# A change to a kernel

A Trainium2 kernel in raw Bass. Each change is traced through the code before it is run; then its result is given, and at the end why.

## The inputs

From the reference program:

~~~python
D_MODEL = 2048
BATCH = 1
SEQ = 256
DEPTH = 2
CHUNK = 64
N_MIXERS = 2
Q_BLOCK = 128
MLA_HEADS = 16
QK_NOPE = 128
QK_ROPE = 64
V_HEAD = 128
Q_LORA = 512
KV_LORA = 512
ROPE_THETA = 10000.0
MLA_QK = QK_NOPE + QK_ROPE
MLA_WIDTH = MLA_HEADS * V_HEAD
MLA_IN = Q_LORA + KV_LORA + QK_ROPE + MLA_WIDTH
ML_HEADS = 8
ML_QK = 128
ML_V = 256
ML_QK_WIDTH = ML_HEADS * ML_QK
ML_WIDTH = ML_HEADS * ML_V
CONV_W = 4
ML_IN = 2 * ML_QK_WIDTH + 2 * ML_WIDTH + 2 * ML_HEADS + ML_WIDTH
ALPHA = (2 * DEPTH) ** 0.25
BETA = (8 * DEPTH) ** -0.25
EPS = 1e-6
DEPTH_2 = 1
HEAD_DIM = 128
N_HEADS_A = D_MODEL // 256
N_KV_A = max(1, N_HEADS_A // 4)
N_HEADS_B = D_MODEL // 256
GRID_W = 64
NA_ROWS = 8
NA_COLS = 16
ROPE_AXIS_DIM = HEAD_DIM // 2
D_FF = -(-(8 * D_MODEL) // (3 * 256)) * 256
NORM_EPS = 1e-6
D_IN = sum(IN_SPLITS)
_drawn_inputs = setup_inputs
def setup_inputs(seed=0):
    out = dict(first_inputs(seed))
    for name, value in second_inputs(seed + 1).items():
        if name != "x":
            out[name + "_2"] = value
    return out
def setup_inputs(seed=0):
    import zlib
    import numpy as np
    out = dict(_drawn_inputs(seed))
    spreads = {}
    factors = {'mla_q_norm': 8.0,
     'mla_kv_norm': 8.0,
     'ml_conv_b': 8.0,
     'ml_head_norm': 8.0,
     'b_ada_2': 3.21,
     'norm1_w_2': 8.0,
     'q_norm_w_2': 8.0,
     'k_norm_w_2': 8.0,
     'nat_rpb_2': 8.0,
     'norm2_w_2': 3.644}
    for name, (base, spread) in spreads.items():
        noise = np.random.default_rng([zlib.crc32(name.encode()), seed]).standard_normal(out[name].shape)
        drawn = base * np.exp(spread * noise) if base else spread * noise
        out[name] = __import__('jax').numpy.asarray(drawn.astype(out[name].dtype))
    for name, factor in factors.items():
        out[name] = (out[name] * factor).astype(out[name].dtype)
    return out
~~~

## The kernel

This version passes the check below. Parts that the changes do not touch are left out, as marked.

~~~python
from contextlib import ExitStack
import concourse.bass as bass
from concourse import mybir
import numpy as np
ALU = mybir.AluOpType
ACT = mybir.ActivationFunctionType
AX_X = mybir.AxisListType.X
F32 = mybir.dt.float32
F32R = mybir.dt.float32r
I32 = mybir.dt.int32
P = 128
SEQ = 256
TOK = SEQ // P
D = 2048
KD = D // P
COLS = 1024
HALF = 512
RING = 4
# ... lines 19 to 23 left out
ML_H, ML_QK, ML_V = 8, 128, 256
# ... lines 25 to 28 left out
PAD_ROWS = GRID_W - NA_COLS
HD_SCALE = float(HD) ** -0.5
# ... lines 31 to 37 stand in the diff
    PACK[_name] = (sum(n for _, n in PACK.values()), _n)
N_PACK = sum(n for _, n in PACK.values())
# ... lines 40 to 51 left out
B_MO = B_Z0 + 16
B_CONV = B_MO + 32
B_VOZ = B_CONV + 32
# ... lines 55 to 62 left out
B_FFN = B_WO + 32
B_DOWN = B_FFN + 16 * FFN_PASSES
# ... lines 65 to 71 stand in the diff
    "ada2@1:dve h2Ta:split5 ffn0:product1 h2Tb@0:split4 ffn1@0:product1").split() \
    + [f"ffn{i}:product1" for i in range(2, FFN_PASSES)] + ["down0:dve", "g2:act", "down1@1:dve"]
GROUP = {}
LAST_IN_GROUP = {}
FREED = {}
# ... lines 77 to 88 left out
    FREED[_name] = (_kind, _total[_kind])
# ... lines 90 to 98 left out
for _p in range(FFN_PASSES):
    LAST_BLOCK[f"ffn{_p}"] = B_FFN + 16 * (_p + 1)
BANKS_BEFORE = {_name: 4 * _n for _n, _name in enumerate(
    ("cT", "x1Ta", "x1Tb", "yTa", "yTb", "hTa", "hTb", "mTa", "mTb", "h2Ta", "h2Tb"))}
TURN_COUNT = {}
# ... lines 104 to 110 stand in the diff
for _p in range(1, 9):
    ADA_BESIDE[f"ffn{_p}"] = 8
# ... lines 113 to 133 left out
ADA_FIRST = {}
for _name, _n in ADA_BESIDE.items():
    ADA_FIRST[_name] = sum(ADA_BESIDE[_m] for _m in ADA_FIRST)
N_UNITS = sum(ADA_BESIDE.values()) // KD
def two_block_kernel(nc, positions, x, xT, pack, const, gate_b, qk_norm, rpbT, mla_w_in, mla_w_qb, mla_w_kvb,
# ... lines 139 to 142 left out
    with ExitStack() as ctx:
        def at(name, kb, shape, dt=F32):
            return nc.alloc_sbuf_tensor_at(name, shape, dt, offset=BASE + int(kb * K))
# ... lines 146 to 148 left out
        hi = at("hi", 16, [P, RING, COLS], F32R)
        lo = at("lo", 32, [P, RING, COLS], F32R)
        XH = at("XH", 48, [P, KD, SEQ], F32R)
        XL = at("XL", 64, [P, KD, SEQ], F32R)
# ... lines 153 to 178 left out
        rsum = at("rsum", 199.625, [P, 32])
        rinv = at("rinv", 199.75, [P, 32])
# ... lines 181 to 186 stand in the diff
        decay = at("decay", 192.5, [P, 2, 384])
        select = at("select", 195.5, [P, ML_H, P], F32R)
# ... lines 189 to 211 left out
        squares_turned = at("squares_turned", 156, [P, FFN_PASSES, COLS])
# ... lines 213 to 271 left out
        ps = ctx.enter_context(nc.psum_tensor("ps", [P, 8 * HALF], F32))
# ... lines 273 to 278 left out
        taps_done = sem("taps_done")
# ... lines 280 to 282 left out
        freed_sem = {"act": sem("act_freed"), "dve": sem("dve_freed"), "split": tile_split, "taps": taps_done,
# ... lines 284 to 288 left out
        s_dve, s_act = sem("s_dve"), sem("s_act")
        events = {}
        def ev(name):
            if name not in events:
                events[name] = sem("e_" + name)
            return events[name]
        A1 = {n: sem(f"mla_{n}") for n in ("scored", "maxed", "exped", "turned", "copied", "summed", "scaled", "backed",
                                           "hi", "lo")}
        A3 = {n: sem(f"blk_{n}") for n in ("scored", "maxed", "exped", "normed", "turned", "copied", "summed", "hi",
# ... lines 298 to 307 left out
        M2 = {n: sem(f"ml_{n}") for n in ("prep", "prepc", "st", "bc", "arg", "exp", "w", "pv", "h", "sq", "y",
                                          "hi")}
        def col(name, k):
            o = PACK[name][0] + k
# ... lines 312 to 319 stand in the diff
            return ev("first_half"), HALVES.index(name) + 1
        def three_of(name):
            return ev("three_quarters"), THREES.index(name) + 1
# ... lines 323 to 326 left out
        def grp(name):
            return GROUP[name] * 4 * HALF
        def row0_at(q):
            return grp("lo1") + 2 * q * HALF
        def T(name, tok, w=COLS):
# ... lines 332 to 343 left out
        COPIES = {"ada1a": P, "ada1": P // 2, "ada2": P // 2}
        def columns(name, n):
            o = grp(name) + KD * n * COPIES[name]
            return ps[:, o:o + KD * COPIES[name]].rearrange("p (k c) -> p k c", k=KD)[:, :, 0]
        x_starts = (0, 2, 4, 8, 12, KD)
# ... lines 349 to 357 stand in the diff
            return ps[:, g:g + 4 * HALF].rearrange("p (t c n) -> p t c n", t=TOK, c=2)
        block = ctx.enter_context(nc.Block())
        @block.sync
        def _(sp):
            def rows(w, k):
                return w[bass.ds(k * P, P), :] if not isinstance(k, int) else w[k * P:(k + 1) * P, :]
            def stream(n0, nb, source):
                first = 0
                if n0 == 0:
                    for j in range(RING):
                        dst, src = source(j, j)
                        if j == 0:
                            sp.dma_start(dst[:, HALF:COLS], src[:, HALF:COLS]).then_inc(w_landed[j], 16)
                        else:
                            sp.dma_start(dst, src).then_inc(w_landed[j], 16)
# ... lines 373 to 375 left out
                    for j in range(RING, nb):
                        if j % RING == 0:
                            load_x(j // RING + 1)
                        dst, src = source(j, j % RING)
                        sp.wait_ge(lo_ready, j - RING + 1)
                        sp.dma_start(dst, src).then_inc(w_landed[j % RING], 16)
                    return
                with sp.Fori(first, nb // RING) as g:
                    for j in range(RING):
                        dst, src = source(RING * g + j, j)
                        sp.wait_ge(lo_ready, n0 + RING * g + j - RING + 1)
                        sp.dma_start(dst, src).then_inc(w_landed[j], 16)
# ... lines 388 to 413 left out
            def load(name, dst, src):
                sp.dma_start(dst, src).then_inc(ev(name), 16)
# ... lines 416 to 418 left out
            def blocks(n0, nb, w, c0, beside):
# ... lines 420 to 430 left out
            def first_rows(b):
                if b == 4:
                    sp.wait_ge(block_done, B_CONV)
# ... lines 434 to 498 left out
        def _(pool):
            def load(name, dst, src):
                pool.dma_start(dst, src).then_inc(ev(name), 16)
# ... lines 502 to 506 left out
            def ada_units(u0, u1):
                def four(u, g, wait):
                    for j in range(RING):
                        if wait:
                            pool.wait_ge(ada_used, 16 * u + (RING * g + (j - RING + 1)))
                        pool.dma_start(ada_raw[:, j, :],
                                       w_ada[0][bass.ds((RING * g + j) * P, P), bass.ds(u * HALF, HALF)]) \
                            .then_inc(ada_landed[j], 16)
                if u0 == 0:
                    four(0, 0, False)
                    with pool.Fori(1, KD // RING) as g:
                        four(0, g, True)
                    u0 = 1
                with pool.Fori(u0, u1) as u:
                    with pool.Fori(0, KD // RING) as g:
                        four(u, g, True)
                ada_sent[0] = 16 * u1
            ada_sent = [0]
            def ada_to(m1):
                for m in range(ada_sent[0], min(m1, 16 * N_UNITS)):
                    u, k = divmod(m, KD)
                    if m >= RING:
                        pool.wait_ge(ada_used, m - RING + 1)
# ... lines 530 to 541 stand in the diff
                    pool.dma_start(dst[32 * c:32 * c + 32, :].rearrange("p (a n) -> p a n", a=4), part) \
                        .then_inc(rows_moved, 16)
            def init_acc(acc, b0, n, zeroed):
# ... lines 545 to 547 left out
                pool.dma_start(acc[0:1, :], b_ada[0:1, b0:b0 + n]).then_inc(bias_landed, 16)
# ... lines 549 to 555 left out
                load("gate_bias", gate_bias[32 * half:32 * half + 8, :], gate_b[8 * half:8 * half + 8, :])
            pool.wait_ge(block_done, 8)
# ... lines 558 to 564 stand in the diff
                     ml_w_in[0][4 * q * P:4 * (q + 1) * P, 6144:6160].rearrange("(k p) n -> p k n", p=P))
# ... lines 566 to 573 stand in the diff
            for half in range(2):
                load("padded", padded[half, PAD_ROWS:PAD_ROWS + REL_C, :].rearrange("j (h i) -> j h i", h=N_A),
                     rpbT[:, :, 5 - half:5 - half + REL_R])
# ... lines 577 to 584 stand in the diff
            pool.wait_ge(ev("padded"), 96)
            for qc in range(GRID_W):
# ... lines 587 to 589 left out
            ada_units(12, 20)
# ... lines 591 to 599 left out
        def _(act):
# ... lines 601 to 605 left out
            def hi_block(n, j, count):
# ... lines 607 to 609 left out
                nc.scalar.copy(hi[:, j, :], raw[:, j, :]).then_inc(hi_ready, 1)
# ... lines 611 to 618 left out
            def rest(n0, nb, g0=1):
                c0 = landed(n0, 0)
                with act.Fori(g0, nb // RING) as g:
                    for j in range(RING):
                        hi_block(RING * g + (n0 + j), j, 16 * g + c0)
            def rest_blocks(n0, b0, b1, before=lambda b: None):
                for b in range(b0, b1):
                    before(b)
                    hi_block(n0 + b, b % RING, landed(n0 + b, b % RING))
            def turn(name):
                act.wait_ge(*complete(name))
                return grp(name)
            def bank_turned(name, n):
                act.wait_ge(tiles_turned, BANKS_BEFORE[name] + n + 1)
            def each_tok(name, dst, func=None, scale=1.0, width=COLS, src=lambda ap: ap, first=None):
# ... lines 634 to 643 left out
                ins.then_inc(freed_sem["act"], 1)
            def whole(name, dst, scale=1.0, width=4 * HALF):
                g = turn(name)
                src = ps[:, g:g + width]
                (nc.scalar.mul(dst, src, scale) if scale != 1.0 else nc.scalar.copy(dst, src)) \
                    .then_inc(freed_sem["act"], 1)
# ... lines 650 to 667 left out
            def gate_hi(dst, units):
                act.wait_ge(ada_used, 16 * units)
                for q in range(2):
                    cols_ = slice(q * COLS, (q + 1) * COLS)
                    nc.scalar.copy(dst[:, cols_], acc_g[:, cols_]).then_inc(ev("gate_hi"), 1)
# ... lines 673 to 715 left out
            def key_rope_before(b):
                if b == 9:
                    act.wait_ge(*complete("kr"))
                    nc.scalar.copy(krf[:, :], ps[:, grp("kr"):grp("kr") + SEQ]).then_inc(freed_sem["act"], 1)
# ... lines 720 to 726 left out
            ins.then_inc(freed_sem["act"], 1)
# ... lines 728 to 760 left out
            def mla_copy(h):
# ... lines 762 to 764 left out
                nc.scalar.copy(probT[:, :], ps[:, mla_turned:mla_turned + 3 * P]).then_inc(A1["copied"], 1)
            def mla_hi(h):
                act.wait_ge(A1["backed"], h + 1)
                nc.scalar.copy(YH[:, mla_head(h), :], ps[:, mla_back:mla_back + SEQ]).then_inc(A1["hi"], 1)
# ... lines 769 to 771 left out
            for k in range(24):
# ... lines 773 to 776 left out
                if k == 7:
                    act.wait_ge(*half_of("z0"))
                    nc.scalar.copy(z_tok[:, 0, 0:COLS], T("z0", 0)).then_inc(ev("z0_freed0"), 1)
                if k == 8:
                    act.wait_ge(*complete("z0"))
                    nc.scalar.copy(z_tok[:, 1, 0:COLS], T("z0", 1)).then_inc(freed_sem["act"], 1)
# ... lines 783 to 788 left out
                if k == 9:
                    act.wait_ge(ev("z0_freed0"), 1)
                    act.wait_ge(freed_sem["act"], FREED["z0"][1])
# ... lines 792 to 811 left out
            turn("ada1a")
            nc.scalar.copy(mods[:, 0, :], columns("ada1a", 0)).then_inc(freed_sem["act"], 1)
            fourth(B_CONV)
            ln0 = ("x1_full", lambda k: col("ln_w0", k), lambda k: col("ln_b0", k))
            operand_part(("x1Ta", "x1Tb"), 0, *ln0)
            norm_first(1)
            rest_blocks(B_CONV, 4, 8)
# ... lines 819 to 846 stand in the diff
            first4(B_VOZ + 16)
            act.wait_ge(ev("neg_abs"), 1)
# ... lines 849 to 855 stand in the diff
            nc.scalar.copy(ge_parts[0:8, :], ge[:, :]).then_inc(ev("ge_hi"), 1)
            first4(B_VOZ + 32)
            v_out("mv1", 1)
            rest(B_VOZ + 32, 16)
            first4(B_VOZ + 48)
            each_tok("mo_0", lambda t: oz[:, t, 0:COLS], ACT.Sigmoid)
            rest(B_VOZ + 48, 16)
# ... lines 863 to 883 left out
            for name, k0, b0, b1 in (("yTa", 0, 3, 9), ("yTb", 8, 9, 16)):
                for k in range(0 if k0 else 2, 8):
# ... lines 886 to 888 left out
                    nc.scalar.mul(XH[:, k0 + k, :], ps[:, o:o + SEQ], col("head_norm", k0 + k)).then_inc(M2["hi"], 1)
# ... lines 890 to 903 left out
            def row_copy(q):
                cols_ = slice(q * COLS, (q + 1) * COLS)
                nc.scalar.copy(X[:, 0, cols_], ps[:, row0_at(q):row0_at(q) + COLS]).then_inc(ev("row_copied"), 1)
# ... lines 907 to 928 left out
            act.wait_ge(freed_sem["dve"], FREED["ada1"][1])
# ... lines 930 to 957 left out
            def blk_exps(p):
# ... lines 959 to 972 left out
                if p >= 2:
                    h = p - 2
                    H, _, hh = blk_head(h)
# ... lines 976 to 1025 left out
            scratch = lambda t, q: h_norm[:, t, q * COLS:(q + 1) * COLS]
# ... lines 1027 to 1037 left out
            def ffn_silu(p):
                g = turn(f"ffn{p}")
                if p:
                    act.wait_ge(*squares_of(f"ffn{p - 1}"))
                nc.scalar.activation(tmp[:, :].rearrange("p (t n) -> p t n", t=TOK), gate_up(g)[:, :, 0, :],
                                     ACT.Silu).then_inc(ev("ffn_silu"), 1)
            def ffn_hi(p):
                act.wait_ge(*rows_of(f"ffn{p}"))
# ... lines 1046 to 1088 left out
        def _(dve):
            own = [0]
            def mark(ins):
                own[0] += 1
                ins.then_inc(s_dve, 1)
                return own[0]
# ... lines 1095 to 1118 left out
            def rest(n0, nb, name=None, hooks=(), g0=1):
                if name not in ADA_BESIDE and not hooks:
                    with dve.Fori(g0, nb // RING) as g:
                        for j in range(RING):
                            lo_block(RING * g + (n0 + j), j)
                    return
                rest_blocks(n0, RING, nb, nb, name, hooks)
            def rest_blocks(n0, b0, b1, nb, name=None, hooks=(), before=lambda b: None, beside=None):
                name, start = beside or (name, 0)
                nb -= start
                count = ADA_BESIDE.get(name, 0)
                for b in range(b0, b1):
                    before(b)
                    lo_block(n0 + b, b % RING)
                    done = b - start - RING
                    for m in range(count * done // (nb - RING), count * (done + 1) // (nb - RING)):
                        ada_block((ADA_FIRST[name] + m) // KD, (ADA_FIRST[name] + m) % KD)
                    if done < len(hooks):
                        hooks[done]()
# ... lines 1138 to 1150 stand in the diff
            def rsqrt(n, scale, src, event=None, at=0):
                a, y, t = ra[:, at:at + n], ry[:, at:at + n], rt[:, at:at + n]
# ... lines 1153 to 1211 left out
            def residual(name, q, between=(skip,) * 3):
                turn(name)
                for tok in range(TOK):
# ... lines 1215 to 1219 left out
                    else:
                        free(ins)
                        dve.wait_ge(freed_sem["dve"], FREED[name][1])
# ... lines 1223 to 1227 left out
            def last_residual(name, tok):
# ... lines 1229 to 1237 left out
                else:
                    free(ins)
                    dve.wait_ge(freed_sem["dve"], FREED[name][1])
# ... lines 1241 to 1314 left out
            rest_blocks(B_C, 4, 16, 16, hooks=[skip] * 3 + [angle_table, angle_turns, lambda: angle_rests((0, 1)),
                                                            lambda: angle_rests((2, 3)), angle_quarter, angle_bounds, fold_table, skip,
                                                            key_lo],
                        before=lambda b: x_lo(b // RING + 1) if b % RING == 0 else None)
# ... lines 1319 to 1409 left out
            def mla_lo(h):
                dve.wait_ge(A1["hi"], h + 1)
                hd = mla_head(h)
                nc.vector.tensor_tensor(YL[:, hd, :], ps[:, mla_back:mla_back + SEQ], YH[:, hd, :].bitcast(F32),
                                        ALU.subtract).then_inc(A1["lo"], 1)
# ... lines 1415 to 1450 left out
            def quarter(name, tok, c, event):
                dve.wait_ge(*event)
                for cc in c:
# ... lines 1454 to 1457 left out
                    if tok == 1 and cc == 1:
                        free(ins)
                        dve.wait_ge(freed_sem["dve"], FREED[name][1])
# ... lines 1461 to 1481 left out
            def x1_rows(i):
                def do():
                    tok = i // 2
                    if i == 0:
                        dve.wait_ge(ev("rows0"), 64)
                        dve.wait_ge(*complete("x1Tb"))
# ... lines 1488 to 1495 left out
            rest_blocks(B_CONV, 4, 8, 16, "mlq")
            split_operand(1, "x1_full", B_CONV)
# ... lines 1498 to 1504 stand in the diff
                    k = b - 5
                    f = 8 * q + k
# ... lines 1507 to 1529 stand in the diff
            link(nc.vector.tensor_scalar(gf[:, :], ps[32:40, g:g + SEQ], gate_bias[32:40, :], None, ALU.add))
            mark(nc.vector.tensor_tensor(gi[:, :], ps[64:72, g:g + SEQ], gi[:, :], ALU.add))
            free(nc.vector.tensor_tensor(gf[:, :], ps[96:104, g:g + SEQ], gf[:, :], ALU.add))
            dve.wait_ge(freed_sem["dve"], FREED["gates"][1])
# ... lines 1534 to 1536 left out
            first4(B_VOZ + 16)
# ... lines 1538 to 1540 left out
            link(nc.vector.tensor_tensor_scan(gF[:, :], gM[:, :], gf[:, :], 0.0, ALU.mult, ALU.add))
            link(nc.vector.tensor_tensor(gi[:, :], gi[:, :], gF[:, :], ALU.subtract))
            link(nc.vector.tensor_tensor_scan(gM[:, :], gi[:, :], gi[:, :], 0.0, ALU.max, ALU.max))
# ... lines 1544 to 1550 stand in the diff
              .then_inc(ev("heads_ready"), 1)
            one, two = (ident[:, o:o + ML_H].unsqueeze(2).broadcast_to([P, ML_H, P]) for o in (0, 32))
            nc.vector.tensor_tensor(select[:, :, :], one, two, ALU.add).then_inc(ev("heads_ready"), 1)
            rest(B_VOZ + 32, 16, "mo_0")
            first4(B_VOZ + 48)
            rest(B_VOZ + 48, 16, "mo_1")
            first4(B_VOZ + 64)
            def gate_z(name, q):
                dve.wait_ge(freed_sem["act"], FREED[name][1])
# ... lines 1560 to 1632 left out
            def split_y(name, k0, ks):
                for k in ks:
# ... lines 1635 to 1637 left out
                    else:
                        dve.wait_ge(M2["hi"], k0 + (k | 1) - 1)
# ... lines 1640 to 1805 left out
            def blk_lo(h):
                H, L, hh = blk_head(h)
# ... lines 1808 to 1925 left out
            for p in range(FFN_PASSES):
                n0 = B_FFN + 16 * (p + 1)
                nb = 16 if p < FFN_PASSES - 1 else KF
# ... lines 1929 to 1939 left out
            dve.wait_ge(freed_sem["act"], FREED["g2"][1])
# ... lines 1941 to 1975 left out
        def _(pe):
            mm = nc.tensor.matmul
            def start(name):
                if LAST_IN_GROUP[name] is not None:
                    kind, n = FREED[LAST_IN_GROUP[name]]
                    pe.wait_ge(freed_sem[kind], n)
                return grp(name)
            def done(ins):
# ... lines 1984 to 1994 left out
            def token_major(name, n0, nb, H, L, need=None, width=COLS, per_block=1, blocks=None,
                            then=lambda b: None, half_done=False, first_free=None, second_free=None):
                b0, b1 = blocks or (0, nb)
                g = start(name) if b0 == 0 and first_free is None else grp(name)
                if first_free is not None:
                    pe.wait_ge(*first_free)
                for b in range(b0, b1 - RING if half_done else b1):
                    pe.wait_ge(lo_ready, n0 + b + 1)
                    for sub in range(per_block):
                        if need is not None:
                            pe.wait_ge(*need(b * per_block + sub))
                        for tok in range(TOK):
                            if first_free is not None and b == 0 and tok == 1:
                                start(name)
                                if second_free is not None:
                                    pe.wait_ge(*second_free)
                            ins = token_part(g, nb * per_block, H, L, b, tok, per_block, sub)
                    ins.then_inc(block_done, 1)
                    then(b)
                if half_done:
                    for b in range(b1 - RING, b1):
                        pe.wait_ge(lo_ready, n0 + b + 1)
                        if need is not None:
                            pe.wait_ge(*need(b))
                        ins = token_part(g, nb, H, L, b, 0)
                    ins.then_inc(ev("first_half"), 1)
                    if half_done == "quarters":
                        for b in range(b1 - RING, b1):
                            ins = token_part(g, nb, H, L, b, 1, cs=(0,))
                        ins.then_inc(ev("three_quarters"), 1)
                    for b in range(b1 - RING, b1):
                        token_part(g, nb, H, L, b, 1, cs=(1,) if half_done == "quarters" else None) \
                            .then_inc(block_done, 1)
            def feature_block(g, k, j, H, L, first, last):
                for m in range(8):
                    for w, x, lead in ((hi, H, True), (hi, L, False), (lo, H, False)):
                        o = g + m * SEQ
# ... lines 2032 to 2054 stand in the diff
                    feature_block(g, b, b % RING, lambda k: H[:, k, :], lambda k: L[:, k, :], b == 0, b == nb - 1)
                if nb > RING and blocks is None:
                    with pe.Fori(1, nb // RING) as gg:
                        for j in range(RING):
                            pe.wait_ge(lo_ready, RING * gg + (n0 + j + 1))
                            feature_block(g, RING * gg + j, j, lambda k: H[:, bass.ds(k, 1), :].rearrange(flat),
                                          lambda k: L[:, bass.ds(k, 1), :].rearrange(flat), False, True)
# ... lines 2062 to 2098 left out
            def first_block(g, b):
                for c in range(2):
                    for w, xs in ((hi, (XH, XL)), (lo, (XH,))):
                        if b == 0 and c == 0:
                            pe.wait_ge(ev("hi0_half" if w is hi else "lo0_half"), 1)
                        else:
                            pe.wait_ge(hi_ready if w is hi else lo_ready, b + 1)
                        for x in xs:
                            pe.wait_ge(ev("x_hi" if x is XH else "x_lo"), 1)
# ... lines 2108 to 2117 left out
            token_major("c", B_C, 16, XH, XL, lambda k: (ev("x_lo"), k // 2 + 1 if k < 4 else k // 4 + 2),
                        blocks=(2, 16))
            def key_rope_after(b):
                if b == 4:
                    small_linear("kr", ROPE, 1)
                if b == 7:
                    g = start("krt")
                    pe.wait_ge(ev("fold"), 1)
                    pe.wait_ge(freed_sem["act"], FREED["kr"][1])
# ... lines 2127 to 2146 left out
            def mla_scores(h):
                if h:
                    pe.wait_ge(A1["exped"], h)
                else:
                    pe.wait_ge(ev("krT_zero"), 2)
                    pe.wait_ge(freed_sem["act"], FREED["v1"][1])
                hd = mla_head(h)
                for blk, (o, nk) in enumerate(MLA_UNITS):
                    t = slice(blk * P, (blk + 1) * P)
                    dst = ps[:, mla_score + o:mla_score + o + nk]
                    mm(dst, qT[:, hd, t], kT[:, hd, 0:nk], start=(blk == 0), stop=False, skip_group_check=True)
                    ins = mm(dst, qrT[:, hd // 2, t], krT[:, hd % 2, 0:nk], start=False, stop=True,
                             skip_group_check=True)
# ... lines 2160 to 2178 left out
            def mla_backs(h):
                pe.wait_ge(A1["scaled"], h + 1)
                if h:
                    pe.wait_ge(A1["lo"], h)
# ... lines 2183 to 2205 left out
            def out_part(b, tok):
                if tok == 0:
                    pe.wait_ge(lo_ready, B_MO + b + 1)
                    pe.wait_ge(A1["lo"], b + 1)
                if b == 0 and tok == 0:
                    pe.wait_ge(ev("z0_freed0"), 1)
                if b == 0 and tok == 1:
                    pe.wait_ge(freed_sem["act"], FREED["z0"][1])
# ... lines 2214 to 2238 left out
            pe.wait_ge(A1["lo"], MLA_H)
# ... lines 2240 to 2250 left out
            start("x1Ta")
# ... lines 2252 to 2254 left out
            unread(grp("mlq"), 1)
            turn_first("x1Ta", X, x1_ready, first_token)
# ... lines 2257 to 2268 stand in the diff
            def prepare_heads():
                pe.wait_ge(freed_sem["act"], FREED["mo_1"][1])
# ... lines 2271 to 2278 left out
            def head_scores(h):
# ... lines 2280 to 2282 left out
                mm(ps[:, b:b + SEQ], select[:, h, :], ge_parts[:, :], start=True, stop=True,
                   skip_group_check=True).then_inc(M2["bc"], 1)
# ... lines 2285 to 2289 left out
                mm(ps[:, b + SEQ:b + SEQ + P], kk[:, P:SEQ], qq[:, P:SEQ], start=True, stop=True,
                   skip_group_check=True).then_inc(M2["st"], 1)
# ... lines 2292 to 2316 left out
            pe.wait_ge(M2["w"], ML_H)
# ... lines 2318 to 2327 left out
            def ada_row(name, src, count):
                g = start(name)
                pe.wait_ge(ev("gate_lo"), count)
                for n in range(4):
                    for part in (src, gate_lo):
                        ins = mm(ps[:, g + n * HALF:g + (n + 1) * HALF], ones[:, :].bitcast(F32R),
                                 part[:, n * HALF:(n + 1) * HALF], start=part is src, stop=part is gate_lo,
                                 skip_group_check=True)
# ... lines 2336 to 2338 left out
            for n in range(4):
                if n == 0:
                    pe.wait_ge(ev("x2_weighted0"), 1)
                if n == 2:
                    pe.wait_ge(freed_sem["dve"], FREED["lo1"][1])
                o = row0_at(n // 2) + n % 2 * HALF
                mm(ps[:, o:o + HALF], ident[:, :], row_b[:, n * HALF:(n + 1) * HALF], start=True, stop=False,
                   skip_group_check=True)
            for n in range(4):
# ... lines 2348 to 2351 left out
                ins = mm(ps[:, o:o + HALF], scale0[:, :], X[:, 0, n * HALF:(n + 1) * HALF], start=False, stop=True,
                         skip_group_check=True)
# ... lines 2354 to 2382 left out
            def blk_head_step(p):
# ... lines 2384 to 2394 left out
                if 2 <= p:
# ... lines 2396 to 2400 left out
                    for t in range(TOK):
                        v = vb_tok[:, t, h * HD:(h + 1) * HD] if h < N_A \
                            else kva_tok[:, t, N_KV + (h - N_A) // (N_A // N_KV), :]
                        ins = mm(ps[:, o:o + SEQ], v, probT2[:, t, :], start=(t == 0), stop=(t == TOK - 1),
                                 skip_group_check=True)
# ... lines 2406 to 2489 left out
    tok = np.arange(SEQ)
# ... lines 2491 to 2496 left out
def kernel(**inputs):
# ... lines 2498 to 2524 left out
    for n, (shape, dtype) in enumerate(_OUTS):
        aps.append(nc.dram_tensor(f"out_{n}_dram", shape, mybir.dt.from_np(np.dtype(dtype)),
                                  kind="ExternalOutput").ap())
# ... lines 2528 to 2530 left out
~~~

## The check

Each version is built for the chip and then run in the instruction-level simulator with its race detector on. The run must end, and the outputs must be finite and agree with the reference within bounds. A version can fail by a data race, a semaphore race, a deadlock, NaN or inf, wrong values, a read of memory that it has not written, or a refusal by the build. The simulator fills memory that was never written with NaN and refuses most reads of bytes that still belong to an earlier tile.

## Change 1, to the kernel above

~~~diff
--- before.py
+++ after.py
@@ -31,7 +31,7 @@
 D_FF = 5632
 KF = D_FF // P
 FFN_PASSES = D_FF // HALF
-REGROUPED = () + tuple(f"ffn{_p}" for _p in range(FFN_PASSES))
+REGROUPED = ("mlq", "mlk",) + tuple(f"ffn{_p}" for _p in range(FFN_PASSES))
 PACK = {}
 for _name, _n in (("q_norm", 4), ("kv_norm", 4), ("ln_w0", 16), ("ln_b0", 16), ("head_norm", 16), ("conv_w", 64),
                   ("conv_b", 16), ("norm1", 16), ("norm2", 16), ("c", 16)):
@@ -65,7 +65,7 @@
 TURN_PLAN = (
     "c:dve kr@0:act krt@0:act krT@0:act z1@1:act cT@0:split8 qr@1:act qn0@0:act qn1@1:act qrT@0:dve kn0@1:dve "
     "kn1@0:act v0@1:act v1@0:act z0@1:act mo0@1:dve mo1@0:dve "
-    "ada1a@1:act x1Ta@1:split5 mlq@0:taps8 x1Tb:split4 mlk@1:taps8 mv0:act gates:dve mv1@1:act mo_0:act mo_1:act mz0:act mz1@0:act "
+    "ada1a@1:act x1Ta@1:split5 mlq@0:dve x1Tb:split4 mlk@1:dve mv0:act gates:dve mv1@1:act mo_0:act mo_1:act mz0:act mz1@0:act "
     "yTa:split8 lo0:dve yTb:split8 lo1@1:dve "
     "ada1@0:dve hTa@0:split5 qa@1:act hTb@0:split4 kva@0:act qb:act kb:act g1@0:act qaT@0:act kaT@0:act vb@1:act "
     "ga0@0:act ga1@0:act gb0@0:act gb1:act oa0:dve ob0:dve oa1:dve ob1:dve mTa:split4 wo0:dve mTb:split4 wo1@0:dve "
@@ -104,7 +104,7 @@
 for _name in GROUP:
     if _name not in LAST_BLOCK and _name not in BANKS_BEFORE:
         TURN_COUNT[_name] = len(TURN_COUNT) + 1
-ADA_BESIDE = {"z1": 16, "kv": 12, "z0": 16, "mo0": 16, "mo1": 14, "mlq": 0, "mlk": 4, "mv0": 16, "mv1": 20, "mo_0": 20,
+ADA_BESIDE = {"z1": 16, "kv": 12, "z0": 16, "mo0": 16, "mo1": 14, "mlq": 0, "mlk": 14, "mv0": 16, "mv1": 10, "mo_0": 20,
               "mo_1": 20, "mz0": 6, "mz1": 6, "lo0": 8, "lo1": 10,
               "qa": 8, "kb": 12, "vb": 16, "ga0": 12, "ga1": 12, "gb0": 12, "gb1": 16, "oa0": 6, "ob0": 6, "oa1": 6,
               "ob1": 6, "wo0": 12, "wo1": 12}
@@ -181,6 +181,10 @@
         qkT = at("qkT", 144, [P, ML_H, 2, SEQ])
         h_tok = at("h_tok", 144, [P, ML_H, TOK, ML_V])
         mv = at("mv", 160, [P, TOK, ML_H, ML_V + 1])
+        conv_turned = at("conv_turned", 185, [P, ML_H * SEQ])
+        conv_regrouped = at("conv_regrouped", 160, [P, ML_H * SEQ])
+        conv_in = (at("conv_in0", 168, [P, ML_H, SEQ]), at("conv_in1", 193, [P, ML_H, SEQ]))
+        conv_rows = nc.dram_tensor("conv_rows", [2, P, ML_H * SEQ], F32, kind="Internal").ap()
         conv_tmp = at("conv_tmp", 177, [P, 8, SEQ])
         oz = at("oz", 176.5, [P, TOK, D])
         z_tmp = at("z_tmp", 136, [P, TOK, COLS])
@@ -312,8 +316,11 @@
             return pk[:, o:o + 1]
         HALVES = ("z0", "mo1", "lo1", "ga0", "ga1", "ob1", "wo1", "down1")
         THREES = ("mo1", "down1")
+        FROM_PSUM = ("mlq", "mlk")
         def squares_of(name):
-            return ev("squares_turned"), REGROUPED.index(name) + 1
+            if name in FROM_PSUM:
+                return freed_sem["dve"], FREED[name][1]
+            return ev("squares_turned"), [n for n in REGROUPED if n not in FROM_PSUM].index(name) + 1
         def rows_of(name):
             return rows_moved, 80 * (REGROUPED.index(name) + 1)
         def half_of(name):
@@ -349,9 +356,11 @@
         X_PARTS = len(x_starts) - 1
         def x_part(q):
             return slice(x_starts[q], x_starts[q + 1])
-        def by_quarter(m, p):
-            return m[:, 4 * p:4 * p + 4, :].rearrange("p f (t a e) -> p a f t e", t=TOK, a=4) \
+        def by_quarter(m, p, n=4):
+            return m[:, n * p:n * p + n, :].rearrange("p f (t a e) -> p a f t e", t=TOK, a=4) \
                 .rearrange("p a f t e -> p a (f t) e")
+        def quarters(m):
+            return m.rearrange("p (a f s) -> p a f s", a=4, s=32)
         def gate_columns(part):
             return small_parts[:, :, part, :].rearrange("p k (h e) -> p k h e", h=2)[:, :, :, 0:ML_H]
         def gate_up(g):
@@ -530,12 +539,13 @@
                     pool.dma_start(ada_raw[:, m % RING, :], w_ada[0][k * P:(k + 1) * P, u * HALF:(u + 1) * HALF]) \
                         .then_inc(ada_landed[m % RING], 16)
                     ada_sent[0] = m + 1
-            def regroup(name, dst, src, scratch):
+            def regroup(name, dst, src, scratch, meanwhile=lambda: None):
                 n = src.shape[1] // 4
                 pool.wait_ge(*squares_of(name))
                 if REGROUPED.index(name):
                     pool.wait_ge(rows_moved, 80 * REGROUPED.index(name))
                 pool.dma_start(scratch, src).then_inc(rows_moved, 16)
+                meanwhile()
                 pool.wait_ge(rows_moved, 80 * REGROUPED.index(name) + 16)
                 for c in range(4):
                     part = scratch.rearrange("(a i) n -> i a n", a=4)[:, :, c * n:(c + 1) * n]
@@ -558,7 +568,9 @@
             load("small1", small_raw[:, :, :],
                  mla_w_in[0][:, 2 * LORA:2 * LORA + ROPE].rearrange("(k p) n -> p k n", p=P))
             ada_units(0, 5)
+            ada_to(ADA_FIRST["mlk"] + RING)
             pool.wait_ge(ev("x1_rows"), 4)
+            regroup("mlq", conv_regrouped[:, :], conv_turned[:, :], conv_rows[0])
             nc.gpsimd.memset(small_parts[:, :, :, :].bitcast(F32), 0.0).then_inc(ev("small_zero"), 1)
             for q in range(4):
                 load("small2", gate_raw[:, 4 * q:4 * q + 4, :],
@@ -566,8 +578,11 @@
                 if q == 1:
                     init_acc(acc_g[:, :], 2 * D, D, 12)
                 if q:
-                    ada_to(80 + 2 * q)
-            ada_to(96)
+                    ada_to(ADA_FIRST["mlk"] + 5 + 2 * q + RING)
+            ada_to(ADA_FIRST["mv0"] + RING)
+            regroup("mlk", conv_regrouped[:, :], conv_turned[:, :], conv_rows[1],
+                    lambda: ada_to(ADA_FIRST["mv0"] + 4 + RING))
+            ada_to(ADA_FIRST["mv1"] + RING)
             pool.wait_ge(*complete("gates"))
             load("causal", causal[:, :], cst("causal"))
             row = N_A * REL_R
@@ -577,8 +592,8 @@
                 for end, r0 in enumerate((0, PAD_ROWS + REL_C)):
                     load("padded", padded[half, r0:r0 + PAD_ROWS, :].rearrange("j c -> (j c)")
                          .rearrange("(p n) -> p n", p=32), cst("zeros", 64 * half + 32 * end, 64 * half + 32 * end + 32))
-            ada_units(6, 10)
-            ada_units(10, 12)
+            ada_to(16 * 7)
+            ada_units(7, 12)
             pool.wait_ge(*complete("ada1"))
             pool.wait_ge(tile_split, SPLIT_BASE["hTa"] + 5)
             init_acc(acc_s[:, :, :].rearrange(flat), 3 * D, 2 * D, 20)
@@ -819,28 +834,35 @@
             operand_part(("x1Ta", "x1Tb"), 1, *ln0)
             rest_blocks(B_CONV, 8, 16)
             def conv_before(q):
-                g = grp(("mlq", "mlk")[q])
                 def do(b):
                     for k in range(2 * (b - 4), 2 * (b - 4) + 2) if b < 8 else ():
                         f = 8 * q + k
-                        nc.scalar.activation(conv_tmp[:, k, :], ps[:, g + k * SEQ:g + (k + 1) * SEQ], ACT.Identity,
+                        nc.scalar.activation(conv_tmp[:, k, :], conv_in[q][:, k, :], ACT.Identity,
                                              scale=col("conv_w", 3 * 16 + f), bias=col("conv_b", f)) \
                           .then_inc(ev("last_tap"), 1)
                     if 8 <= b < 16:
                         act.wait_ge(taps_done, 8 * q + b - 7)
                         nc.scalar.activation(qkT[:, b - 8, q, :], conv_tmp[:, b - 8, :], ACT.Silu).then_inc(ev("qk"), 1)
                 return do
+            def conv_copy(q):
+                act.wait_ge(*rows_of(("mlq", "mlk")[q]))
+                nc.scalar.copy(by_quarter(conv_in[q], 0, ML_H), quarters(conv_regrouped[:, :])) \
+                  .then_inc(ev("conv_copied"), 1)
             first4(B_CONV + 16)
-            turn("mlq")
-            rest_blocks(B_CONV + 16, 4, 16, conv_before(0))
+            rest_blocks(B_CONV + 16, 4, 15)
+            conv_copy(0)
+            rest_blocks(B_CONV + 16, 15, 16)
+            act.wait_ge(ev("conv_copied"), 1)
             first4(B_VOZ)
-            turn("mlk")
-            rest_blocks(B_VOZ, 4, 9, conv_before(1))
+            rest_blocks(B_VOZ, 4, 9, conv_before(0))
             act.wait_ge(ev("small_zero"), 1)
             act.wait_ge(ev("small2"), 64)
             nc.scalar.copy(gate_columns(0), gate_raw[:, :, :].rearrange("p k (h e) -> p k h e", h=2)) \
               .then_inc(ev("small_hi"), 1)
-            rest_blocks(B_VOZ, 9, 16, conv_before(1))
+            rest_blocks(B_VOZ, 9, 15, conv_before(0))
+            conv_copy(1)
+            rest_blocks(B_VOZ, 15, 16, conv_before(0))
+            act.wait_ge(ev("conv_copied"), 2)
             def v_out(name, q):
                 each_tok(name, lambda t: mv[:, t, 4 * q:4 * q + 4, 0:ML_V],
                          src=lambda ap: ap.rearrange("p (h e) -> p h e", e=ML_V))
@@ -849,7 +871,7 @@
             link(nc.scalar.activation(ge[:, :], ge[:, :], ACT.Exp))
             nc.scalar.activation(ge[:, :], ge[:, :], ACT.Ln, bias=1.0).then_inc(ev("log1p"), 1)
             v_out("mv0", 0)
-            rest(B_VOZ + 16, 16)
+            rest_blocks(B_VOZ + 16, 4, 16, conv_before(1))
             act.wait_ge(ev("stabiliser"), 1)
             nc.scalar.activation(gF[:, :], gF[:, :], ACT.Exp, scale=-1.0).then_inc(ev("exp_m"), 1)
             act.wait_ge(ev("ge_zero"), 1)
@@ -1138,13 +1160,16 @@
             def turn(name):
                 dve.wait_ge(*complete(name))
                 return grp(name)
-            def turn_squares(dst, src, f):
+            def turn_squares(dst, src, f, done=None):
                 n = f * TOK * 32
                 for c in range(4):
                     ins = nc.vector.transpose(
                         dst[:, c * n:(c + 1) * n].rearrange("p (f t e) -> p f t e", f=f, t=TOK),
                         src.rearrange("p t (f c e) -> p c f t e", c=4, e=32)[:, c])
-                ins.then_inc(ev("squares_turned"), 1)
+                ins.then_inc(ev("squares_turned") if done is None else done, 1)
+            def turn_result(name, dst):
+                g = turn(name)
+                turn_squares(dst, ps[:, g:g + 4 * HALF].rearrange("p (t n) -> p t n", t=TOK), 8, freed_sem["dve"])
             def free(ins):
                 ins.then_inc(freed_sem["dve"], 1)
             rms_done = [0]
@@ -1498,7 +1523,6 @@
             rest_blocks(B_CONV, 8, 16, 16, "mlq", [skip] * 5 + [x1_rows(0), skip, x1_rows(1), skip, x1_rows(2), skip,
                                                                 x1_rows(3)])
             def conv_before(q):
-                g = grp(("mlq", "mlk")[q])
                 def do(b):
                     if not 5 <= b < 13:
                         return
@@ -1507,23 +1531,24 @@
                     dve.wait_ge(ev("last_tap"), 8 * q + (k | 1) + 1)
                     for s in range(1, TAPS):
                         ins = nc.vector.scalar_tensor_tensor(
-                            out=conv_tmp[:, k, s:], in0=ps[:, g + k * SEQ:g + (k + 1) * SEQ - s],
+                            out=conv_tmp[:, k, s:], in0=conv_in[q][:, k, 0:SEQ - s],
                             scalar=col("conv_w", (TAPS - 1 - s) * 16 + f), in1=conv_tmp[:, k, s:],
                             op0=ALU.mult, op1=ALU.add)
                         ins.then_inc(taps_done, 1) if s == TAPS - 1 else link(ins)
                 return do
             first4(B_CONV + 16)
-            turn("mlq")
-            rest_blocks(B_CONV + 16, 4, 16, 16, "mlk", before=conv_before(0))
+            turn_result("mlq", conv_turned[:, :])
+            rest_blocks(B_CONV + 16, 4, 16, 16, "mlk")
             first4(B_VOZ)
-            turn("mlk")
+            dve.wait_ge(*rows_of("mlq"))
+            turn_result("mlk", conv_turned[:, :])
             for tok in range(TOK):
                 mark(nc.vector.memset(mv[:, tok, :, ML_V:ML_V + 1], 1.0))
-            rest_blocks(B_VOZ, 4, 10, 16, "mv0", before=conv_before(1))
+            rest_blocks(B_VOZ, 4, 10, 16, "mv0", before=conv_before(0))
             dve.wait_ge(ev("small_hi"), 2)
             nc.vector.tensor_tensor(gate_columns(1), gate_raw[:, :, :].rearrange("p k (h e) -> p k h e", h=2),
                                     gate_columns(0).bitcast(F32), ALU.subtract).then_inc(ev("small_lo"), 1)
-            rest_blocks(B_VOZ, 10, 16, 16, "mv0", before=conv_before(1))
+            rest_blocks(B_VOZ, 10, 16, 16, "mv0", before=conv_before(0))
             g = turn("gates")
             dve.wait_ge(ev("gate_bias"), 32)
             mark(nc.vector.tensor_scalar(gi[:, :], ps[0:8, g:g + SEQ], gate_bias[0:8, :], None, ALU.add))
@@ -1544,7 +1569,8 @@
             mark(nc.vector.tensor_scalar(ge[:, :], gM[:, :], -1.0, None, ALU.mult))
             nc.vector.tensor_tensor(gF[:, :], gF[:, :], gM[:, :], ALU.add).then_inc(ev("stabiliser"), 1)
             nc.vector.memset(ge_parts[:, :].bitcast(F32), 0.0).then_inc(ev("ge_zero"), 1)
-            rest(B_VOZ + 16, 16, "mv1")
+            rest_blocks(B_VOZ + 16, 4, 16, 16, "mv1", before=conv_before(1))
+            dve.wait_ge(taps_done, 16)
             first4(B_VOZ + 32)
             dve.wait_ge(ev("ge_hi"), 1)
             nc.vector.tensor_tensor(ge_parts[32:40, :], ge[:, :], ge_parts[0:8, :].bitcast(F32), ALU.subtract) \
@@ -2032,23 +2058,23 @@
                         ins = mm(ps[:, o:o + SEQ], w[:, j, m * P:(m + 1) * P], x(k),
                                  start=first and lead and m % 2 == 0, stop=last and w is lo, skip_group_check=True)
                 ins.then_inc(block_done, 1)
-            def feature_first(n0, g, H, L, need):
+            def token_first(name, n0, need):
+                g = start(name)
                 pe.wait_ge(hi_ready, n0 + 1)
                 pe.wait_ge(*need(0))
-                for w, x in ((hi, H), (hi, L), (lo, H)):
+                for w, x in ((hi, XH), (hi, XL), (lo, XH)):
                     if w is lo:
                         pe.wait_ge(lo_ready, n0 + 1)
-                    for m in range(8):
-                        o = g + m * SEQ
-                        ins = mm(ps[:, o:o + SEQ], w[:, 0, m * P:(m + 1) * P], x[:, 0, :],
-                                 start=w is hi and x is H and m % 2 == 0, stop=False, skip_group_check=True)
+                    for tok in range(TOK):
+                        for c in range(2):
+                            o = g + (2 * tok + c) * HALF
+                            ins = mm(ps[:, o:o + HALF], x[:, 0, tok * P:(tok + 1) * P], w[:, 0, c * HALF:(c + 1) * HALF],
+                                     start=w is hi and x is XH, stop=False, skip_group_check=True)
                 ins.then_inc(block_done, 1)
-            def feature_major(name, n0, nb, H, L, need=None, blocks=None, hi_first=False):
+            def feature_major(name, n0, nb, H, L, need=None, blocks=None):
                 b0, b1 = blocks or (0, RING)
                 g = start(name) if b0 == 0 else grp(name)
-                if hi_first:
-                    feature_first(n0, g, H, L, need)
-                for b in range(b0 + hi_first, b1):
+                for b in range(b0, b1):
                     pe.wait_ge(lo_ready, n0 + b + 1)
                     if need is not None:
                         pe.wait_ge(*need(b))
@@ -2257,12 +2283,13 @@
             turn_first("x1Ta", X, x1_ready, second_token)
             unread(grp("mlq"), 2)
             x1_tiles = chunks_ready("x1Ta")
-            feature_major("mlq", B_CONV, 16, XH, XL, x1_tiles, blocks=(0, 5), hi_first=True)
+            token_first("mlq", B_CONV, x1_tiles)
+            token_major("mlq", B_CONV, 16, XH, XL, x1_tiles, blocks=(1, 5))
             pe.wait_ge(ev("normed0"), 2)
             pe.wait_ge(ev("normed1"), 2)
             transposes("x1Tb", operand_tiles(X, 8))
-            feature_major("mlq", B_CONV, 16, XH, XL, x1_tiles, blocks=(5, 16))
-            feature_major("mlk", B_CONV + 16, 16, XH, XL)
+            token_major("mlq", B_CONV, 16, XH, XL, x1_tiles, blocks=(5, 16))
+            token_major("mlk", B_CONV + 16, 16, XH, XL)
             token_major("mv0", B_VOZ, 16, XH, XL, then=lambda b: small_linear("gates", 40, 2) if b == 13 else None)
             for n, name in enumerate(("mv1", "mo_0", "mo_1")):
                 token_major(name, B_VOZ + 16 * (n + 1), 16, XH, XL)
~~~

### Trace

1. Hunks in order.
- REGROUPED gains mlq and mlk. TURN_PLAN frees both through `dve` instead of `taps8`. ADA_BESIDE sets mlk 4→14 and mv1 20→10.
- New SBUF: conv_turned at 185, conv_regrouped at 160, conv_in0 at 168, conv_in1 at 193. New DRAM: conv_rows.
- squares_of has a PSUM case. by_quarter takes n. quarters is new.
- Pool: regroup takes `meanwhile`, is called for mlq and mlk, and the ada_to counts move.
- ACT: conv_copy is added, and the taps of half 0 and half 1 move one weight group later, reading conv_in.
- DVE: turn_result (transposes PSUM→conv_turned), taps read conv_in, and a `taps_done, 16` wait is added.
- PE: token_first and token_major replace the feature-major products of mlq and mlk.

2. Do the ada counts still agree? 4+20 = 14+10, so the total is unchanged. ADA_FIRST is 16+12+16+16+14+0 = 74 for mlk, 88 for mv0, 104 for mv1 and 114 for mo_0. Pool sends 80 in `ada_units(0, 5)`. `ada_to(78)` adds nothing. Then come 85, 87, 89 and 92. The last of these waits for ada_used 88, exactly the end of mlk. `ada_to(96)` waits for 92, inside mv0, and `ada_to(108)` for 104. `ada_to(112)` waits for 108, inside mv1. `ada_units(7, 12)` begins at 112. The counts fit.

3. Does rows_moved count right? One regroup gives 16 + 4·16 = 80. rows_of is 80 for mlq, 160 for mlk and 240 for ffn0. squares_of for ffn0 filters out the two PSUM names and yields 1. Each turn_result increments the dve freed semaphore once, which matches `dve` in the plan. Consistent.

4. Can the regroup of mlk block for ever? Its `meanwhile` waits for ada_used up to 92. DVE reaches 92 in `rest_blocks(B_VOZ, 4, 10, ...)`: 16 units over 12 blocks, so 4 are done by b=6. Before that it runs conv_before(0) at b=5 (k=0), which waits for last_tap 2. ACT supplies 2 at b=4 from conv_in0, already filled. ACT's wait for rows_of mlk stands only at b=15. No cycle shows.

5. Layout of the products. token_first writes four 512-column banks, `(2*tok + c) * HALF`, with start set on hi×XH only, so each bank opens once. turn_result reads the four banks as p t n, n = 1024, and transposes 32×32 blocks. Its output is 4·8·2·32 = 2048 per partition, and conv_turned holds 2048. In by_quarter with n=8, p=0, 256 = 2·4·32 gives [P,4,16,32]; quarters gives 2048 = 4·16·32. The shapes agree. VectorE may write SBUF from a PSUM source.

6. Address spans in KiB:
- conv_regrouped 160–168
- conv_in0 168–176
- conv_tmp 177–185
- conv_turned 185–193
- conv_in1 193–201
- mv: 2·8·257·4 = 16448 bytes, 160–176.06
- oz 176.5–192.5
- decay 192.5–195.5
- select 195.5–199.5
- rsum and rinv 199.625–199.875

The new buffers therefore share bytes with mv, oz, decay, select, rsum and rinv. Each needs an order.

7. select against conv_in1: select is written after `dve.wait_ge(taps_done, 16)`. ACT's first-tap reads of conv_in1 precede the taps through last_tap, so select is closed. The writer of decay is not printed. oz is first written by ACT for mo_0, past conv_before(1). Its Silu waits reach taps_done 16, so DVE's taps are finished with conv_tmp, and conv_turned's bytes were read by the regroup whose rows ACT awaited.

8. mv against conv_in0 for v_out("mv0"): ACT writes mv data after `rest_blocks(B_VOZ, 15, 16, conv_before(0))`, whose b=15 step waits for taps_done 8. All taps of half 0 have then read conv_in0. conv_copied 2 covers the read of conv_regrouped. This use is ordered.

9. mv against conv_in0 for the ones column. DVE still runs `mark(nc.vector.memset(mv[:, tok, :, ML_V:ML_V + 1], 1.0))` right after `turn_result("mlk", ...)`, before the taps of half 0. Are those elements inside live buffers? In fp32 elements from 160 KiB, the column lands at tok·2056 + h·257 + 256. tok 0: 256, 513, …, 1798, 2055. tok 1: 2312, 2569, …, 3854, 4111. conv_in0 begins at element 2048. So 2055 is conv_in0 row k=0 column 7, 2312 is k=1 column 8, and 3854 is k=7 column 14. Only 4111 lies past it. Before the change no conv input stood there; taps read PSUM.

10. Is conv_in0 live at that time? ACT writes it in conv_copy(0) during B_CONV+16 and then waits for conv_copied 1 before `first4(B_VOZ)`. DVE's memset follows its own `first4(B_VOZ)` and turn("mlk"), so the copy is normally in place. The readers come later: ACT `conv_tmp[:, k, :], conv_in[q][:, k, :]` at b=4..7 of B_VOZ, and DVE taps at b=5..12. The memset overwrites the input before the DVE taps read it.

11. Does anything order ACT's k=0 read against the memset? ACT at b=4 calls before(4) ahead of hi_block, after its first four hi blocks. It waits for nothing DVE signals after the memset: small_zero and the later waits stand further down. In the other direction, DVE between first4(B_VOZ) and the memset waits for rows_of mlq (Pool) and mlk's completion (PE), neither of which follows ACT's read; last_tap is awaited only at b=5. The engines run their own streams and synchronise only by semaphores, as the Trainium skill's architecture page states. The read of row 0, covering column 7, and the write of element 2055 are unordered.

12. The same column meets conv_regrouped. The mlk regroup DMAs fill elements 0..2047 after the memset; `meanwhile` waits for ada_used 92, which DVE raises past the memset. That pair is likely ordered, but the tok 0 ones for h=0..6 are then lost under conv data. No printed line writes them again. The softmax-like denominators would be wrong.

13. Remaining places. `ada_units(7, 12)` keeps four in flight as before. conv_turned's second fill waits for rows_of mlq, so the first scratch DMA has read it. conv_regrouped's second fill follows mlk's completion; ACT's copy finished before first4(B_VOZ), and DVE's first4 presumably needs those hi blocks, though that body is left out.

14. Forecast. The counts and the regroup protocol hold. The unmoved memset of mv's ones column falls in bytes that now hold conv_in0 and soon hold the second conv_regrouped. The earliest fault is the unordered pair of ACT's read of conv_in0 row 0 and DVE's memset, which the race detector should report. Wrong values would follow in any case.

Verdict before the run: it fails with a data race (chance of passing: 4 in 100).

### Result

The version failed with a data race.

~~~text
RaceCondition: Single-core race (core 0)
WRITE(mv_84) without proper synchronization with prior op READ(conv_in0_87) which is Activation instruction #272, but this WRITE is only synchronized with Activation instructions through #271.
Prior Instruction I-3685 : ACT Activation out=[dt.float32@conv_tmp_89_set:[[2048, 128], [1, 256]]] in=[dt.float32@conv_in0_87_set:[[2048, 128], [1, 256]], dt.float32@pk_138_set+120:[[184, 128], [1, 1]], dt.float32@pk_138_set+104:[[184, 128], [1, 1]], 0] func=ActivationFunctionType.Identity  update:S[e_last_tap]++1
Current Instruction I-6966 : DVE Memset out=[dt.float32@mv_84_set+256:[[4112, 128], [257, 8]]] mode=Const constant=1065353216  update:S[s_dve]++1
~~~

## Trying a fix

Steps 9 to 11 found this: `mv_84_set+256` with step 257 reaches element 2055, column 7 of `conv_in0` row k=0, which Activation #272 (I-3685) reads. Memset I-6966 is ordered only through #271. Step 12's loss under `conv_regrouped` needs the same later place.

~~~diff
--- before.py
+++ after.py
@@ -1543,6 +1543,4 @@
             dve.wait_ge(*rows_of("mlq"))
             turn_result("mlk", conv_turned[:, :])
-            for tok in range(TOK):
-                mark(nc.vector.memset(mv[:, tok, :, ML_V:ML_V + 1], 1.0))
             rest_blocks(B_VOZ, 4, 10, 16, "mv0", before=conv_before(0))
             dve.wait_ge(ev("small_hi"), 2)
@@ -1570,6 +1568,9 @@
             nc.vector.tensor_tensor(gF[:, :], gF[:, :], gM[:, :], ALU.add).then_inc(ev("stabiliser"), 1)
             nc.vector.memset(ge_parts[:, :].bitcast(F32), 0.0).then_inc(ev("ge_zero"), 1)
-            rest_blocks(B_VOZ + 16, 4, 16, 16, "mv1", before=conv_before(1))
+            rest_blocks(B_VOZ + 16, 4, 13, 16, "mv1", before=conv_before(1))
             dve.wait_ge(taps_done, 16)
+            for tok in range(TOK):
+                link(nc.vector.memset(mv[:, tok, :, ML_V:ML_V + 1], 1.0))
+            rest_blocks(B_VOZ + 16, 13, 16, 16, "mv1")
             first4(B_VOZ + 32)
             dve.wait_ge(ev("ge_hi"), 1)
~~~

By b=13 DVE has awaited `last_tap` 16, which ACT raises only past its `conv_in0` reads and `conv_copied` 2, and `taps_done` 16 ends DVE's taps. The ones then survive, and the last `lo_block` calls put them before PE finishes mv1. The split keeps the ada counts and still guards `select`. `link` is likely mark plus a wait. The main risk is a hidden fault at `decay`, `rsum` or `rinv`, whose writers are left out. Chance of passing: 82 in 100.

The patched version passed the check.

The run confirms the move; the patched version was not run on a chip. It cures the fault: the ones are written only after the half 0 readers and the second fill. It gives up the early memset, and mv1's last three `lo_block` calls now stand behind `taps_done` 16 and the ones. The body of `link` was a guess, and no run shows that it was needed over `mark`. The place also rests on left-out lines: the body of `lo_block` and the PE reads of `mv` are not printed, so that the ones come before those reads is borne out by the passing run, not by the lines shown.

## Why change 1 failed

The rule is that engines are ordered only by semaphores, from the Trainium skill's architecture page. Program order on DVE says nothing of ACT's progress until DVE waits for something that comes after ACT's read, signalled by ACT or by an engine that has waited for it.

In the passing kernel the same memset was safe because the taps read PSUM and neither `conv_in0` nor `conv_regrouped` lay under `mv`.

A chip would be harmed too (not run): by DVE's own order the ones corrupt inputs before the DVE taps, and the mlk regroup then overwrites seven tok 0 ones.

The trace in hindsight. The forecast of the trace was right, and steps 9 to 11 decided it. The recount gives 74, 88, 104 and 114 for the ada starts, 80 and 160 for `rows_moved`, and 2055, 2312 and 3854 for the ones.

Step 10's hedge that the copy is "normally in place" is settled by the message: `conv_copy(0)`'s copy stands before the reading instruction in ACT's stream, so it is among those that the memset is ordered after. Step 12's second fault, the lost tok 0 ones, is absent in the patched version, whose memset comes after both regroups. The passing run also found nothing wrong with `decay`, `rsum` and `rinv`. Step 7 left `decay` open, and no step closed the other two. Step 13's remark on DVE's `first4` rested on a left-out body.

To carry over. When new scratch is placed over a buffer that is filled later, list every writer of that buffer, small constant fills such as a ones column included, and check that each one that shares bytes with the scratch, and whose value is needed later, is ordered after the last reader and the last fill of the scratch on those bytes.
